# A change to a kernel

A Trainium2 kernel in raw Bass. Each change is traced through the code before it is run; then its result is given, and at the end why.

## The inputs

From the reference program:

~~~python
D_MODEL = 1024
BATCH = 1
SEQ = 256
DEPTH = 2
GRID_W = 64
CTX_LEN = 256
D_MIX = 1024
HEAD_DIM = 64
EPS = 1e-6
A_GROUPS = 4
A_WIDTH = A_GROUPS * HEAD_DIM
CHUNK = 128
B_HEADS = 8
B_KV_HEADS = 2
B_GROUP = B_HEADS // B_KV_HEADS
B_WIDTH = B_HEADS * HEAD_DIM
B_KV_WIDTH = B_KV_HEADS * HEAD_DIM
Q_BLOCK = 128
ATTN_SCALE = HEAD_DIM ** -0.5
ROPE_THETA = 10000.0
HALF_ROT = HEAD_DIM // 2
ROPE_FREQS = HALF_ROT // 2
C_HEADS = 4
C_WIDTH = C_HEADS * HEAD_DIM
M_CHUNK = 128
F_BIAS_LO = 3.0
F_BIAS_HI = 6.0
SPLIT_SIZES = (A_WIDTH, A_WIDTH, A_WIDTH,
               B_WIDTH, B_KV_WIDTH, B_KV_WIDTH, B_WIDTH,
               C_WIDTH, C_WIDTH, C_WIDTH, C_WIDTH, C_WIDTH, 4 * C_HEADS)
D_IN = 3 * A_WIDTH + 2 * B_WIDTH + 2 * B_KV_WIDTH + 5 * C_WIDTH + 4 * C_HEADS
N_MIXERS = 2
N_A_LAYERS = (DEPTH + 1) // 2
N_B_LAYERS = DEPTH // 2
ATTN_SCALE_2 = HEAD_DIM ** -0.5
A_DILATED = ((128, 1), (512, 4), (2048, 16))
A_N_GROUPS = 3
B_HEADS_2 = D_MODEL // HEAD_DIM
def setup_inputs(seed=0):
    out = dict(first_inputs(seed))
    for name, value in second_inputs(seed + 1).items():
        if name != "x":
            out[name + "_2"] = value
    return out
def setup_inputs(seed=0):
    import zlib
    import numpy as np
    out = dict(_drawn_inputs(seed))
    spreads = {}
    factors = {'b_ada': 4.506,
     'g_norm': 5.502,
     'b_s': 8.0,
     'g_q': 8.0,
     'g_k': 8.0,
     'g_head': 8.0,
     'norm_mix_2': 8.0,
     'norm_ffn_2': 4.813,
     'rel_bias_2': 4.696,
     'a_q_norm_2': 8.0,
     'a_k_norm_2': 8.0,
     'b_f_bias_2': 8.0,
     'b_q_norm_2': 8.0,
     'b_k_norm_2': 8.0,
     'router_group_b_2': 7.751,
     'router_expert_b_2': 8.0}
    for name, (base, spread) in spreads.items():
        noise = np.random.default_rng([zlib.crc32(name.encode()), seed]).standard_normal(out[name].shape)
        drawn = base * np.exp(spread * noise) if base else spread * noise
        out[name] = __import__('jax').numpy.asarray(drawn.astype(out[name].dtype))
    for name, factor in factors.items():
        out[name] = (out[name] * factor).astype(out[name].dtype)
    return out
~~~

## The kernel

This version passes the check below. Parts that the changes do not touch are left out, as marked.

~~~python
from contextlib import ExitStack
import numpy as np
import concourse.bass as bass
from concourse import mybir
F32 = mybir.dt.float32
F32R = mybir.dt.float32r
ALU = mybir.AluOpType
ACT = mybir.ActivationFunctionType
AX = mybir.AxisListType
D = 1024
KB = D // 128
T = 4
LAT = (2, 3)
# ... lines 14 to 17 left out
X_DONE = 7
D_IN = 3344
AU, AV, AZ, BQ, BK, BV, BZ, CQ, CK, CV, CO, CZ, CG = 0, 256, 512, 768, 1280, 1408, 1536, 2048, 2304, 2560, 2816, 3072, 3328
# ... lines 21 to 32 left out
HANKEL = 384
# ... lines 34 to 41 left out
def ring_items():
    items = []
# ... lines 44 to 74 left out
    items.append(("moe", 0))
    items.append(("bwf", 0))
    for c in range(6):
        chunk("bwin", 0, c * 512, c * 512 + 512)
    for n in range(2):
# ... lines 80 to 86 stand in the diff
            return es.enter_context(nc.sbuf_tensor(name, [rows, cols], F32))[:, :]
        ring = sb("ring", RING * SLOT)
        X = sb("X", T * D).rearrange("p (t d) -> p t d", t=T)
        XT = sb("XT", KB * 512).rearrange("p (k n) -> p k n", k=KB)
        p_at = nc.sbuf_base
        Pf = sb("P", T * D_IN)
        P = Pf.rearrange("p (t d) -> p t d", t=T)
# ... lines 94 to 108 left out
        K = sb("K", NK)
# ... lines 110 to 112 left out
        M1 = sb("M1", 96).rearrange("p (l s j) -> p l s j", l=2, s=2)
        M2 = sb("M2", 96).rearrange("p (l j) -> p l j", l=2)
        A1 = sb("A1", 32).rearrange("p (l s j) -> p l s j", l=2, s=2)
# ... lines 116 to 134 left out
        ps = es.enter_context(nc.psum_tensor("ps", [128, 4096], F32))[:, :]
        hankel = nc.dram_tensor("hankel", [3, 48, HANKEL], F32).ap()
        def bank(b, lo=0, hi=512):
# ... lines 138 to 142 left out
        eps = K[:, K_EPS:K_EPS + 1]
# ... lines 144 to 148 left out
        ss, rstd = sm(4), sm(4)
        nmax, rsum, rinv = sm(4), sm(4), sm(4)
        hs, hr = sm(40), sm(40)
# ... lines 152 to 157 left out
        lnm, lnv = sm(16), sm(16)
        zmax = sm(1)[0:32, :]
        sem = {}
        def S(name):
            if name not in sem:
                sem[name] = es.enter_context(nc.semaphore(name))
# ... lines 164 to 171 stand in the diff
                     "p2a", "a2p", "x_done", "scores", "nmax_s", "probs", "probs_T", "pt_dve", "pt_act", "pv",
                     "attn_out", "gate_rows", "gate_rows_sb", "yT", "yT_act", "yT_dve", "outp", "hk_ps", "hk_sb", "hk_out", "hk_in",
# ... lines 174 to 199 left out
        def dma_item(sp, n):
            it = flat[n]
            s = full[n % RING]
            if it[0] == "bwf":
                src = A["b_w_in_2"][0, :, 3072:3088].rearrange("(k p) n -> p k n", p=128)
                dst = slot(n)[:, 0:KB * 16].rearrange("p (k n) -> p k n", k=KB)
            else:
# ... lines 207 to 209 left out
                src = w[layer, half * 512:half * 512 + 512, lo:hi].rearrange("(k p) n -> p k n", p=128)
                dst = slot(n)[:, 0:4 * (hi - lo)].rearrange("p (k n) -> p k n", k=4)
            sp.dma_start(dst, src).then_inc(s, 16)
# ... lines 213 to 246 left out
        def _(sp):
            n = 0
            sp.wait_ge(S("vec_in"), 16 * 9)
            while n < len(flat):
                if flat[n][0] != "moe":
                    if n >= RING:
                        sp.wait_ge(*used(n - RING))
# ... lines 254 to 257 left out
                def pair_items(pair, free):
                    for part in range(6):
                        m = first + part
                        free(part)
                        if part < 4:
                            d4 = slot(m).rearrange("p (k w n) -> p k w n", k=4, w=2)
                            lo = (part % 2) * 512
                            for w, name in enumerate(("w_gate_2", "w_up_2")):
                                src = A[name][layer, bass.ds(pair * 2 + part // 2, 1), lo:lo + 512, :]
                                sp.dma_start(d4[:, :, w, :], src.rearrange("e (k p) n -> p (e k) n", p=128)
                                             ).then_inc(full[m % RING], 16)
                        else:
                            src = A["w_down_2"][layer, bass.ds(pair * 2 + part - 4, 1)]
                            sp.dma_start(slot(m).rearrange("p (k n) -> p k n", k=2),
                                         src.rearrange("e (k p) n -> p (e k) n", p=128)).then_inc(full[m % RING], 16)
                first = n
                pair_items(0, lambda part: sp.wait_ge(*used(first + part - RING)))
                with sp.Fori(1, N_EXP // 2) as i:
# ... lines 276 to 282 stand in the diff
        DQT = Pf[:, 0:3072].rearrange("p (a n) -> p a n", a=12)
# ... lines 284 to 310 left out
        def pool_block2(pool):
            pool.wait_ge(S("x_done"), 2)
            for pair in range(8):
                if pair >= 3:
                    pool.wait_ge(S("scores"), JOBS_BLOCK1 + 4 * (pair - 2))
                for g in range(3):
                    base = hankel[g, 16 * g + 2 * pair:16 * g + 2 * pair + 2, :]
                    src = bass.AP(tensor=base.tensor, offset=base.offset, ap=[[1, 128], [HANKEL, 2], [1, 256]])
                    pool.dma_start(HB[:, pair % 3, :, g, :], src).then_inc(S(f"hk_in_{pair % 3}"), 16)
        def act_block2(act, c, link, norm, evict, from_dve, rstd_small, attention, gate_rows_out, s_):
            def qkv(chunks):
                waiting = []
                s = 0
                def transposed():
                    dst, t, slot_ = waiting.pop()
# ... lines 326 to 328 left out
                for kind, _, dst in chunks:
                    for t in range(2):
# ... lines 331 to 341 left out
                        if kind != "v":
                            waiting.append((dst, t, s))
# ... lines 344 to 348 left out
            def moe(i, done):
                act.wait_ge(S("x_done"), done)
# ... lines 351 to 353 left out
                s_.activation(XP[:, 0], XT[:, :, 256:512], ACT.Copy).then_inc(S("x_hi"), 1)
                first = index[("moe", i, 0, 0)]
                def high(pair, m):
# ... lines 357 to 365 left out
                    s_.activation(WP[:, m % CONV, 0], slot(first + part), ACT.Copy).then_inc(S("w_hi"), 1)
# ... lines 367 to 390 left out
                gate_rows_out(1)
                high(0, 1)
                high(0, 2)
                for n in (8, 2):
                    from_dve()
                    s_.activation(R[:, 48:48 + n], R[:, 48:48 + n], ACT.Exp).then_inc(S("a2d"), 1)
# ... lines 397 to 399 left out
            act.wait_ge(S("x_done"), 3)
            norm(LAT, lambda s: A2[:, 0, 0, :], lambda s: M2[:, 0, 0:8])
            for half in range(2):
# ... lines 403 to 413 stand in the diff
                evict(FL[:, 16 * t:16 * t + 16], lambda b: b[:, 0:16])
            from_dve()
            link(s_.activation(BB[:, 0:32], BB[:, 0:32], ACT.Exp, scale=-1.0))
            s_.activation(BB[:, 0:32], BB[:, 0:32], ACT.Ln, bias=ones[:, 0:1]).then_inc(S("a2d"), 1)
# ... lines 418 to 425 stand in the diff
                dve.wait_ge(S("evict"), c.up("evict"))
# ... lines 427 to 432 stand in the diff
            def qkv(chunks, gain, before=lambda n: None):
# ... lines 434 to 448 left out
            def moe(i):
# ... lines 450 to 512 left out
                def hidden_low(pair, e):
                    for u in (2 * e, 2 * e + 1):
                        dve.wait_ge(S("moe_hT"), pair * 4 + (32 * i + u + 1))
                        h_ = slice(256 * u, 256 * u + 256)
# ... lines 517 to 542 left out
                to("x_done", ins)
            norm(LAT, lambda s: A2[:, 0, 0, :], lambda s: M2[:, 0, 0:8])
# ... lines 545 to 547 left out
                attention([3 * (t + 1) for t, _ in DJOBS[half]], [O[:, t, 64 * h:64 * h + 64] for t, h in DJOBS[half]],
                          (1, range(6 * half + 3, 6 * half + 6)))
# ... lines 550 to 560 stand in the diff
            link(tt(f, f, rows(FB, 2), ALU.add))
            to("d2a", v.scalar_tensor_tensor(BB[:, 0:32], FL, -1.0, FL, ALU.mult, ALU.max))
            from_act()
            link(v.tensor_scalar(LF, FL, 0.0, -1.0, ALU.min, ALU.mult))
            to("d2p", tt(LF, LF, BB[:, 0:32], ALU.add))
            from_pe()
            to("d2p", v.tensor_copy(NCUM, bank(6, 0, 256)[0:16, :]))
            qkv(forget_chunks(), 2)
# ... lines 569 to 576 stand in the diff
            def qkv(kind_, l, chunks, after=lambda n: None):
                waiting = []
                s = 0
                def transposes():
                    slot_ = waiting.pop()
                    from_dve()
                    if c.up("qk") > 2:
                        pe.wait_ge(S("a2p"), c.at("a2p") - 1)
                    for a in range(4):
                        ins = tp(bank(4 + slot_, 128 * a, 128 * a + 128),
# ... lines 587 to 676 left out
            for half in range(2):
# ... lines 678 to 691 left out
                def values(j, b):
                    t, h = jobs[j]
                    g, kt = (b, 0) if t == 0 else (b // 2, b % 2)
# ... lines 695 to 705 stand in the diff
                unit(lambda b: project(b, t, [n], 0, 16, 16, kk=8))
            from_dve()
# ... lines 708 to 710 left out
            from_dve()
            qkv("bwin", 0, forget_chunks())
            def scores(j, o):
# ... lines 714 to 717 left out
                mm(o[:, 0:w], ident[0:16, h:h + 1].to_broadcast([16, 128]), NCUM[:, 0:w], start=False, stop=False)
# ... lines 719 to 726 stand in the diff
        def rows(ap, n):
            return ap.unsqueeze(1).to_broadcast([ap.shape[0], n] + list(ap.shape[1:]))
        XS = Pf[:, 0:T * D].rearrange("p (t d) -> p t d", t=T)
        KD = PTf[:, 0:1024].rearrange("p (t a n) -> p t a n", t=T, a=2)
# ... lines 731 to 733 left out
        YB = [AU, AU + 128, BQ, BQ + 128, BQ + 256, BQ + 384, CO, CO + 128]
        @block.gpsimd
        def _(pool):
            nc.gpsimd.memset(RELB[32:33, :], NEG).then_inc(S("chain_pool"), 1)
            pool.dma_start(RELB[0:32, :], A["rel_bias_2"]).then_inc(S("rel_in"), 16)
# ... lines 739 to 743 left out
            for l in range(2):
                tiles = slice(0, T) if l == 0 else slice(2, T)
                for half, w in enumerate((CQ, CV)):
                    pool.wait_ge(S("bz_tanh"), 2 * l + half + 1)
                    e, x = P[:, tiles, w:w + 256], P[:, tiles, BZ + 256 * half:BZ + 256 * half + 256]
                    nc.gpsimd.tensor_scalar(e, e, 0.5, 0.5, ALU.mult, ALU.add).then_inc(S("chain_pool"), 1)
# ... lines 750 to 757 stand in the diff
            s_ = nc.scalar
            def link(ins):
                ins.then_inc(S("chain_act"), 1)
                act.wait_ge(S("chain_act"), c.up("chain_act"))
# ... lines 762 to 764 left out
            def load(dst, src):
                nonlocal n
                act.dma_start(dst, src).then_inc(S("rows_in" if n >= 9 else "vec_in"), 16)
                n += 1
            for name, at in (("c", VC), ("c_ctx", VCC), ("c_2", VC2), ("g_norm", VG), ("norm_mix_2", VNM),
                             ("norm_ffn_2", VNF), ("b_s", VBS)):
                src = A[name]
                if name == "b_s":
                    src = src.rearrange("l g p -> (l g) p")
                elif len(src.shape) == 1:
                    src = src.rearrange("(k p) -> k p", p=128)
                else:
                    src = src.rearrange("l (k p) -> (l k) p", p=128)
# ... lines 778 to 780 left out
            act.dma_start(K, A["consts"]).then_inc(S("const_in"), 16)
# ... lines 782 to 784 left out
            act.dma_start(Pf[0:33, 5000:5000 + 3 * HANKEL], A["bucket_onehot"]).then_inc(S("oh_in"), 16)
            act.wait_ge(S("vec_cols"), 1)
            s_.activation(silu_c, VA[:, 0:24], ACT.Tanh, scale=0.5).then_inc(S("silu_e"), 1)
            for l in range(2):
# ... lines 789 to 794 left out
                load(RW[:, l, :, 0:4], A["router_group_w_2"][l].rearrange("(k p) n -> p k n", p=128))
                load(RW[:, l, :, 4:20], A["router_expert_w_2"][l].rearrange("(k p) n -> p k n", p=128))
                load(WS[:, l], A["w_s"][l].rearrange("g p q -> p g q"))
            for a, name in enumerate(("a_q_norm_2", "a_k_norm_2", "b_q_norm_2", "b_k_norm_2")):
                load(G2[:, a, :], b128(A[name][0]))
            load(FB, b128(A["b_f_bias_2"][0]))
            assert n == NROWS + 9, n
            def ada_rows():
                for i in range(2):
                    act.wait_ge(S("p2a"), c.up("p2a"))
                    s_.activation(Ef[0:2, 512 * i:512 * i + 512], bank(3 + i)[0:2, :], ACT.Copy
                                  ).then_inc(S("a2p"), 1)
            def rstd_of(tiles, scratch):
                for t in tiles:
# ... lines 809 to 816 stand in the diff
                    s_.activation(XS[:, t, :], X[:, t, :], ACT.Identity, scale=rstd[:, t:t + 1]
                                  ).then_inc(S("xs"), 1)
                if mods == 1:
                    ada_rows()
                if mods:
                    act.wait_ge(S("mods_done"), mods)
                for k in range(0, KB, 2):
                    act.wait_ge(S("xs_T"), c.up("xs_T", 2) - 1)
                    for s in ((0, 1) if len(tiles) == 4 else (0,)):
                        lo, hi = (256, 512) if s == 0 else (0, 256)
                        ins = s_.activation(XT[:, k, lo:hi], bank(k, lo, hi), ACT.Identity,
                                            scale=scale(s)[:, k:k + 1], bias=shift(s)[:, k:k + 1])
                    ins.then_inc(S("xt_act"), 1)
            def evict(dst, src):
                u = c.up("evict") - 1
                act.wait_ge(S("proj"), u + 1)
                s_.activation(dst, src(bank(u % 4)), ACT.Copy).then_inc(S("evict"), 1)
            def from_dve():
                act.wait_ge(S("d2a"), c.up("d2a"))
            def tanh(dst, src, scale=0.5):
# ... lines 837 to 844 stand in the diff
                tanh(w[:, 0:n * (hi - lo)].rearrange("p (t n) -> p t n", t=n),
                     P[:, tiles[0]:tiles[0] + n, lo:hi])
            def gelu_part(tiles):
                from_dve()
                n = len(tiles)
                tanh(Ef[:, 0:n * 512], Ef[:, 0:n * 512], GELU)
            def post(l, ci, L):
                if ci == 0:
                    from_dve()
                    link(s_.activation(BB[:, 0:32], BB[:, 0:32], ACT.Exp, scale=-1.0))
                    s_.activation(BB[:, 0:32], BB[:, 0:32], ACT.Ln, bias=ones[:, 0:1]).then_inc(S("a2d"), 1)
                    silu_part(CZ, CZ + 256, L, Ef)
                elif ci == 2:
                    rstd_small(hr, hs, HD)
# ... lines 859 to 865 left out
            def attention(jobs, logs=()):
                J = len(jobs)
                for step in range(J + 1):
                    if step < J:
# ... lines 870 to 874 left out
                        s_.activation(E[:, j % 2, 0:w], ps[:, 1024 * (j % 2):1024 * (j % 2) + w], ACT.Exp,
                                      bias=nmax[:, j % 4:j % 4 + 1], accum_out=rsum[:, j % 4:j % 4 + 1]
                                      ).then_inc(S("probs"), 1)
                        if logs:
                            q, h = logs[j]
                            z = ZM[:, q, 128 * h:128 * h + 128]
                            s_.activation(z, z, ACT.Exp, bias=NMT[:, 4 * q + h:4 * q + h + 1]).then_inc(S("zm_exp"), 1)
# ... lines 882 to 892 left out
            def block1(l):
                L = list(range(T)) if l == 0 else list(LAT)
                if l == 0:
                    act.wait_ge(S("x_in"), 16 * T)
                    act.wait_ge(S("const_in"), 16)
                    act.wait_ge(S("hk_ps"), 3)
                else:
                    act.wait_ge(S("x_done"), l)
                    act.dma_start(GF, b128(A["g_final"])).then_inc(S("gf_in"), 16)
# ... lines 902 to 921 left out
                for half, w in enumerate((CQ, CV)):
                    s_.activation(P[:, L[0]:T, w:w + 256], P[:, L[0]:T, BZ + 256 * half:BZ + 256 * half + 256],
                                  ACT.Tanh, scale=0.5).then_inc(S("bz_tanh"), 1)
                from_dve()
                s_.activation(args, args, ACT.Exp).then_inc(S("a2d"), 1)
                attention([2 if t < 2 else 4 for t, _ in attention_jobs_block1(l)],
                          [(q, h) for q in range(8) if q % 4 >= 2 or l == 0 for h in range(4)])
                for j in range(4):
                    for d in range(2):
                        if j >= 2 or l == 0:
# ... lines 932 to 957 stand in the diff
            c = Count()
            v = nc.vector
            def link(ins):
                ins.then_inc(S("chain_dve"), 1)
                dve.wait_ge(S("chain_dve"), c.up("chain_dve"))
            def to(name, ins):
                ins.then_inc(S(name), 1)
                dve.wait_ge(S(name), c.up(name))
            def tt(out_, a, b, op):
                return v.tensor_tensor(out_, a, b, op)
            def ts(out_, a, s1, s2=None, op0=ALU.mult, op1=ALU.add):
                return v.tensor_scalar(out_, a, s1, s2, op0, op1) if s2 is not None else \
                    v.tensor_scalar(out_, a, s1, None, op0)
            def from_act():
                dve.wait_ge(S("a2d"), c.up("a2d"))
# ... lines 973 to 1010 left out
            def ada_cols():
                if pending:
                    kind, l, ch, a, b = pending.pop()
                    dve.wait_ge(S("ada_cols"), a + 1)
                    src = b.rearrange("p (s j) -> p s j", s=2)
# ... lines 1016 to 1021 left out
            def mods(kind, l):
                ada_cols()
                if kind == "ada":
                    for s in range(2):
                        ins = v.scalar_tensor_tensor(A1[:, l, s, :], M1[:, l, s, 8:16], 1.0,
# ... lines 1027 to 1029 left out
                else:
                    for s, (at, col) in enumerate(((VNM, 8), (VNF, 32))):
                        ins = v.scalar_tensor_tensor(A2[:, l, s, :], M2[:, l, col:col + 8], 1.0,
                                                     VA[:, at + 8 * l:at + 8 * l + 8], ALU.add, ALU.mult)
# ... lines 1034 to 1040 stand in the diff
                        lo, hi = (256, 512) if s == 0 else (0, 256)
                        ins = v.tensor_scalar(XT[:, k, lo:hi], bank(k, lo, hi), scale(s)[:, k:k + 1],
                                              shift(s)[:, k:k + 1], ALU.mult, ALU.add)
                    ins.then_inc(S("xt_dve"), 1)
            def silu_part(lo, hi, tiles, w, sigmoid=False):
                to("d2a", v.memset(gtmp[:, 0:1], 0.0))
                n = len(tiles)
                x = P[:, tiles[0]:tiles[0] + n, lo:hi]
                e = w[:, 0:n * (hi - lo)].rearrange("p (t n) -> p t n", t=n)
                from_act()
# ... lines 1051 to 1053 left out
            def gelu_part(tiles):
# ... lines 1055 to 1059 left out
                to("d2a", tt(e, e, x, ALU.mult))
                from_act()
                link(ts(e, e, 0.5, 0.5))
                link(tt(x, x, e, ALU.mult))
            def qk_norm(l):
                for t in range(T):
                    h0 = 0 if (l == 0 or t >= 2) else 8
                    x = P[:, t, BQ + 64 * h0:BV]
                    e = Ef[:, 64 * h0:640]
                    link(tt(e, x, x, ALU.mult))
# ... lines 1070 to 1075 stand in the diff
                    link(tt(x, x, bc(hr[:, 10 * t + h0:10 * t + 10], HD), ALU.mult))
                    if h0 == 0:
# ... lines 1078 to 1080 left out
                    if t >= 2:
# ... lines 1082 to 1085 left out
                        x4 = P[:, t, BQ:BV].rearrange("p (h a b f) -> p h a b f", h=10, a=2, b=2)
# ... lines 1087 to 1104 left out
                to("d2a", v.scalar_tensor_tensor(BB[:, 0:32], LF, -1.0, LF, ALU.mult, ALU.max))
                from_act()
                link(v.scalar_tensor_tensor(LF, LF, 0.0, BB[:, 0:32], ALU.min, ALU.subtract))
            def layer_norm_v(L):
                n = len(L)
                x = P[:, L[0]:L[0] + n, AV:AZ].rearrange("p t (g d) -> p t g d", g=4)
                m, s = (z[:, 0:4 * n].rearrange("p (t g) -> p t g", t=n) for z in (lnm, lnv))
# ... lines 1112 to 1114 left out
                for t in range(n):
# ... lines 1116 to 1119 left out
                    if t < n - 1:
# ... lines 1121 to 1126 stand in the diff
                if ci == 0:
# ... lines 1128 to 1136 left out
                elif ci == 5:
                    link(ts(P[:, :, CK:CV], P[:, :, CK:CV], 0.125))
                    for t in range(T):
# ... lines 1140 to 1171 left out
            def out_proj(tiles, side):
                dve.wait_ge(S("gate_rows_sb"), c.up("gate_rows_sb", len(set(side(t) for t in tiles))))
                for n in range(2):
                    for t in tiles:
# ... lines 1176 to 1178 left out
                        to("outp_used", tt(Ef[:, 0:512], bank(u % 4), GR[:, side(t), n * 512:n * 512 + 512], ALU.mult))
                        ins = tt(x, x, Ef[:, 0:512], ALU.add)
                        if (n, t) != (1, tiles[-1]):
                            link(ins)
# ... lines 1183 to 1189 stand in the diff
                    units = 4 if (l == 0 or CTX_LAST[k]) else 2
                    if k == 6:
# ... lines 1192 to 1194 left out
                        to("d2p", v.memset(gtmp[:, 0:1], 0.0))
# ... lines 1196 to 1200 left out
                to("d2p", tt(Z, LI, BB[:, 0:32], ALU.subtract))
                from_pe()
                to("d2p", v.tensor_copy(Ef[:, 0:512], bank(4)))
                n = len(L)
                from_pe()
                for g in range(4):
                    src = ps[:, 5 * 512 + g * 256:5 * 512 + g * 256 + 64 * n].rearrange("p (t d) -> p t d", t=n)
# ... lines 1208 to 1217 left out
                for q in range(8):
                    if q % 4 >= 2 or l == 0:
                        from_pe()
                        src = bank((4, 7)[q % 2]).rearrange("p (h s) -> p h s", h=4)
# ... lines 1222 to 1241 left out
                attention([2 if t < 2 else 4 for t, _ in jobs], [P[:, t, BQ + 64 * h:BQ + 64 * h + 64] for t, h in jobs],
# ... lines 1243 to 1249 left out
                x3 = P[:, L[0]:L[0] + n, CQ:CK]
                for t in range(n):
                    e = Ef[:, 0:256].rearrange("p (h d) -> p h d", h=4)
                    xt = x3[:, t].rearrange("p (h d) -> p h d", h=4)
                    link(tt(e, xt, xt, ALU.mult))
# ... lines 1255 to 1262 stand in the diff
                link(tt(x3, x3, rows(GH[:, l, :], n), ALU.mult))
                link(tt(x3, x3, P[:, L[0]:L[0] + n, CZ:CG], ALU.mult))
                y = P[:, L[0]:L[0] + n, CO:CZ]
                to("d2p", tt(y, y, x3, ALU.mult))
# ... lines 1267 to 1271 left out
            def mlstm(l):
                link(v.memset(ST, 0.0))
                for j in range(4):
# ... lines 1275 to 1278 left out
                            to("d2p", tt(VW[:, d], VX[:, tile_of(j, d)], bc(wk[:, 4 * q:4 * q + 4], 65), ALU.mult))
# ... lines 1280 to 1305 left out
                    if j < 3:
# ... lines 1307 to 1315 left out
                        to("d2p", ins)
            for ch in (0, 2):
                ada("ada", 0, ch)
                if ch == 0:
                    for g in range(3):
                        dve.wait_ge(S("hk_ps"), g + 1)
                        ins = v.tensor_copy(Qf[0:48, g * HANKEL:(g + 1) * HANKEL], bank(g, 0, HANKEL)[0:48, :])
# ... lines 1323 to 1346 stand in the diff
            c = Count()
            mm = nc.tensor.matmul
            def tp(o, i):
                n = i.shape[0]
                return nc.tensor.transpose(o, i, ident[0:n, 0:n])
            pe.wait_ge(S("const_in"), 16)
            pe.wait_ge(S("vec_in"), 16 * 9)
            tp(bank(6, 0, 80), vrows[0:80, 0:128])
            tp(bank(6, 80, 128), vrows[0:48, 128:256])
            tp(bank(6, 128, 224), vrows[0:96, 256:384]).then_inc(S("vec_T"), 1)
            pe.wait_ge(S("vec_cols"), 1)
            def ada(sides, to=None):
                a, n = c.up("ada") - 1, c.up("ada_dve")
                pe.wait_ge(S("dve_freed"), 2 * n)
                to = bank(6 + a % 2, 0, 8) if to is None else to
# ... lines 1362 to 1385 left out
            def norm(tiles, blocks=range(KB)):
                for k in blocks:
                    for t in tiles:
                        if k == 0:
                            pe.wait_ge(S("xs"), c.up("xs"))
                        ins = tp(bank(k, 128 * t, 128 * t + 128), XS[:, t, 128 * k:128 * k + 128])
                    ins.then_inc(S("xs_T"), 1)
                if k == KB - 1:
                    pe.wait_ge(S("xt_act"), c.up("xt_act", 4))
                    pe.wait_ge(S("xt_dve"), c.up("xt_dve", 4))
            def unit(fill):
                u = c.up("proj") - 1
                if u >= 4:
                    pe.wait_ge(S("evict"), u - 3)
                fill(bank(u % 4)).then_inc(S("proj"), 1)
# ... lines 1401 to 1408 left out
            def from_dve(n=1):
                pe.wait_ge(S("d2p"), c.up("d2p", n))
# ... lines 1411 to 1446 left out
            def gate_rows(cols):
                for s, col in enumerate(cols):
                    for k in range(KB):
                        ins = mm(ps[:, 2048 + 1024 * s + 128 * k:2048 + 1024 * s + 128 * k + 128],
                                 col[:, k:k + 1].to_broadcast([128, 128]), ident, start=True, stop=True)
                    ins.then_inc(S("gate_rows"), 1)
# ... lines 1453 to 1462 left out
            outp0, gate_sets = [0], [0]
            def block1(l):
# ... lines 1465 to 1497 left out
                tp(bank(7, 64, 192)[0:32, :], Z).then_inc(S("p2d"), 1)
# ... lines 1499 to 1519 left out
                for j in range(4):
# ... lines 1521 to 1541 left out
                    if emit:
                        for d in range(2):
                            t = tile_of(j, d)
                            from_dve()
                            for h in range(4):
                                ins = tp(bank(4 + d, 128 * h, 128 * h + 128), ZM[:, 4 * d + j, 128 * h:128 * h + 128])
# ... lines 1548 to 1551 left out
                        for d in range(2):
                            t = tile_of(j, d)
                            pe.wait_ge(S("a2p"), c.up("a2p"))
                            for h in range(4):
# ... lines 1556 to 1566 stand in the diff
            pe.wait_ge(S("rel_in"), 16)
            pe.wait_ge(S("chain_pool"), 1)
# ... lines 1569 to 1571 left out
            for ch in (1, 3):
                ada_rows(ch)
                if ch == 3:
                    pe.wait_ge(S("hk_sb"), 1)
# ... lines 1576 to 1589 stand in the diff
    i = np.arange(128)
    k[:, K_ID:K_ID + 128] = np.eye(128)
    k[:, K_J:K_J + 128] = np.eye(128)[::-1]
    k[:, K_U:K_U + 128] = i[:, None] <= i[None, :]
    k[:, K_L:K_L + 128] = i[:, None] >= i[None, :]
    k[:, K_MU:K_MU + 128] = np.where(i[None, :] > i[:, None], NEG, 0)
    k[:, K_ML:K_ML + 128] = np.where(i[None, :] < i[:, None], NEG, 0)
    k[:, K_ONE:K_ONE + 128] = 1
    freqs = np.float32(10000.0) ** (-np.arange(16, dtype=np.float32) / np.float32(16))
    for t in range(2):
        s = 128 * t + i
        for half, at in ((0, s // 64), (1, s % 64)):
            angle = at.astype(np.float32)[:, None] * freqs
            lo = K_COS + 64 * t + 32 * half
            k[:, lo:lo + 16] = k[:, lo + 16:lo + 32] = np.cos(angle)
            lo = K_SIN + 64 * t + 32 * half
            k[:, lo:lo + 16], k[:, lo + 16:lo + 32] = -np.sin(angle), np.sin(angle)
    k[:, K_W4:K_W4 + 4] = (4, 3, 2, 1)
    k[:, K_EPS] = EPS
    dist = 255 - np.arange(HANKEL)
    far = np.log(np.maximum(dist, 1).astype(np.float32) / np.float32(16)) / np.float32(np.log(128.0)) * np.float32(16)
    bucket = np.where(dist < 16, np.maximum(dist, 0), np.minimum(16 + far.astype(np.int32), 31))
    hot = np.zeros((33, 3 * HANKEL), np.float32)
    for g, (window, dil) in enumerate(DILATION):
        sees = (dist >= 0) & (dist <= window) & (dist % dil == 0)
        hot[np.where(sees, bucket, 32), g * HANKEL + np.arange(HANKEL)] = 1
    return k, hot
NAMES = ["x", "c", "ctx", "c_ctx", "w_ada", "b_ada", "g_norm", "w_in", "w_s", "b_s", "g_q", "g_k", "b_gates",
         "g_head", "w_out", "g_final", "c_2", "w_ada_2", "b_ada_2", "norm_mix_2", "norm_ffn_2", "rel_bias_2",
# ... lines 1619 to 1635 stand in the diff
~~~

## The check

Each version is built for the chip and then run in the instruction-level simulator with its race detector on. The run must end, and the outputs must be finite and agree with the reference within bounds. A version can fail by a data race, a semaphore race, a deadlock, NaN or inf, wrong values, a read of memory that it has not written, or a refusal by the build. The simulator fills memory that was never written with NaN and refuses most reads of bytes that still belong to an earlier tile. The race detector takes semaphore waits and drains, with what follows from them, as order. Queue order serves between TensorE's matmuls and transposes, except in the row-tile case below; on another engine it does not order a compute instruction's write after an earlier compute instruction's read, whatever the distance. It also counts as data races, when nothing orders them, two engines on one PSUM bank and 32-partition quadrant, reads included; two matmuls from different row tiles of one tiling mode into one bank and quadrant; and two Pool instructions in which different Q7 cores both read or both write the same 16 partitions, the cores being counted from each operand's start partition. A wait on an engine's compute instruction covers its earlier compute instructions. Most reads of SBUF or PSUM bytes last written under another tensor's name are refused, padding included.

## Change 1, to the kernel above

~~~diff
--- before.py
+++ after.py
@@ -80,7 +80,7 @@
         chunk("bwout", 0, n * 512, n * 512 + 512)
     items.append(("moe", 1))
     return items
-def build(nc, A, out, stop=None):
+def build(nc, A, out):
     es = ExitStack()
     with es:
         def sb(name, cols, rows=128):
@@ -164,8 +164,6 @@
             return sem[name]
         full = [S(f"slot_full_{i}") for i in range(RING)]
         items = ring_items()
-        if stop is not None:
-            items = items[:stop[1]]
         for name in ("const_in", "rows_in", "x_in", "oh_in", "chain_dve", "chain_act", "pe_freed", "dve_freed",
                      "vec_T", "vec_cols", "silu_e", "silu_done", "ada_sums", "ada_cols", "mods_done",
                      "sq_sum", "xs", "xs_T", "xt_act", "xt_dve", "proj", "evict", "a2d", "d2a", "p2d", "d2p",
@@ -276,7 +274,7 @@
                     pair_items(i, lambda part: sp.wait_ge(
                         S("w_lo"), i * 6 + (released[first + part][1] - 6)))
                 n = first + 3 * N_EXP
-            sp.wait_ge(S("x_done"), X_DONE if stop is None else stop[2])
+            sp.wait_ge(S("x_done"), X_DONE)
             for t in LAT:
                 sp.dma_start(out[0, (t - 2) * 128:(t - 1) * 128, :], X[:, t, :]).then_inc(S("out_done"), 16)
             sp.wait_ge(S("out_done"), 32)
@@ -403,11 +401,7 @@
                 qkv(dilated_chunks(half))
                 attention([3 * (t + 1) for t, _ in DJOBS[half]])
             out_rows()
-            if stop is not None and stop[0] < 6:
-                return
             moe(0, 4)
-            if stop is not None and stop[0] < 7:
-                return
             act.wait_ge(S("x_done"), 5)
             norm(LAT, lambda s: A2[:, 1, 0, :], lambda s: M2[:, 1, 0:8])
             for t in range(2):
@@ -418,8 +412,6 @@
             qkv(forget_chunks())
             attention([t + 1 for t, _ in FJOBS])
             out_rows()
-            if stop is not None and stop[0] < 8:
-                return
             moe(1, 6)
         def dve_block2(dve, c, link, to, tt, ts, from_act, from_pe, ada, ada_cols, mods, norm, attention, out_proj, v):
             def qk_unit(kind, s, gain):
@@ -427,6 +419,7 @@
                 h_ = slice(8 * s, 8 * s + 8)
                 to("d2a", v.reduce_sum(hs[:, h_], Ef[:, 512 * s:512 * s + 512].rearrange("p (h d) -> p h d", h=8), AX.X))
                 from_act()
+                link(v.reciprocal(hr[:, h_], hr[:, h_]))
                 x = PTf[:, 512 * s:512 * s + 512].rearrange("p (h d) -> p h d", h=8)
                 link(tt(x, x, bc(hr[:, h_], HD), ALU.mult))
                 to("d2p", tt(x, x, rows(G2[:, gain, :], 8), ALU.mult))
@@ -550,11 +543,7 @@
             mods("ada2", 1)
             out_proj(LAT, lambda t: 0)
             c.up("evict", 8)
-            if stop is not None and stop[0] < 6:
-                return
             moe(0)
-            if stop is not None and stop[0] < 7:
-                return
             norm(LAT, lambda s: A2[:, 1, 0, :], lambda s: M2[:, 1, 0:8])
             dve.wait_ge(S("evict"), c.up("evict", 2))
             f = FL.rearrange("p (t h) -> p t h", t=2)
@@ -569,8 +558,6 @@
             attention([t + 1 for t, _ in FJOBS], [O[:, t, 64 * h:64 * h + 64] for t, h in FJOBS])
             out_proj(LAT, lambda t: 0)
             c.up("evict", 8)
-            if stop is not None and stop[0] < 8:
-                return
             moe(1)
         def pe_block2(pe, c, mm, tp, ada, norm, unit, project, from_dve, attention, gate_rows, out_proj, gate_sets):
             gate_sets[0] = 1
@@ -695,11 +682,7 @@
                     return DV[:, kt, g, 64 * (h % 8):64 * (h % 8) + 64]
                 attention([3 * (t + 1) for t, _ in jobs], scores, values, range(6 * half + 3, 6 * half + 6))
             out_part("awout", M2[:, 0, 16:24])
-            if stop is not None and stop[0] < 6:
-                return
             moe(0)
-            if stop is not None and stop[0] < 7:
-                return
             norm(LAT)
             n = index[("bwf", 0)]
             for t in LAT:
@@ -719,8 +702,6 @@
                 return mm(o[:, 128 * t:128 * t + 128], ident, mask[0], start=False, stop=True)
             attention([t + 1 for t, _ in FJOBS], scores, lambda j, b: FV[:, b, 64 * FJOBS[j][1]:64 * FJOBS[j][1] + 64])
             out_part("bwout", M2[:, 1, 16:24])
-            if stop is not None and stop[0] < 8:
-                return
             moe(1)
         def bc(ap, *shape):
             return ap.unsqueeze(len(ap.shape)).to_broadcast(list(ap.shape) + [shape[0]])
@@ -750,8 +731,7 @@
                     chained += 1
                     pool.wait_ge(S("chain_pool"), chained)
                     nc.gpsimd.tensor_tensor(x, x, e, ALU.mult).then_inc(S("bz_silu"), 1)
-            if stop is None or stop[0] > 4:
-                pool_block2(pool)
+            pool_block2(pool)
         @block.scalar
         def _(act):
             c = Count()
@@ -809,8 +789,8 @@
                     ins = s_.activation(scratch[t], X[:, t, :], ACT.Square, accum_out=ss[:, t:t + 1])
                     link(ins)
                 a, b = tiles[0], tiles[-1] + 1
-                link(s_.activation(rstd[:, a:b], ss[:, a:b], ACT.Ln, scale=1.0 / D, bias=eps))
-                link(s_.activation(rstd[:, a:b], rstd[:, a:b], ACT.Exp, scale=-0.5))
+                s_.activation(rstd[:, a:b], ss[:, a:b], ACT.Sqrt, scale=1.0 / D, bias=eps).then_inc(S("a2d"), 1)
+                from_dve()
             def norm(tiles, scale, shift, mods=0):
                 rstd_of(tiles, {t: XS[:, t, :] for t in tiles})
                 for t in tiles:
@@ -837,8 +817,7 @@
                 s_.activation(dst, src, ACT.Tanh, scale=scale).then_inc(S("a2d"), 1)
             def rstd_small(dst, src, n):
                 from_dve()
-                link(s_.activation(dst, src, ACT.Ln, scale=1.0 / n, bias=eps))
-                s_.activation(dst, dst, ACT.Exp, scale=-0.5).then_inc(S("a2d"), 1)
+                s_.activation(dst, src, ACT.Sqrt, scale=1.0 / n, bias=eps).then_inc(S("a2d"), 1)
             def silu_part(lo, hi, tiles, w):
                 from_dve()
                 n = len(tiles)
@@ -932,26 +911,20 @@
                             act.wait_ge(S("p2a"), c.up("p2a"))
                             s_.activation(E[:, d, 0:512], bank(4 + d), ACT.Copy).then_inc(S("a2p"), 1)
                 rstd_small(hs[:, 0:16], hs[:, 0:16], HD)
+                gate_rows_out(2 if l == 0 else 1)
                 for kb in range(8):
                     evict(XT[:, kb, L[0] * 128:512], lambda b: b[:, L[0] * 128:512])
-                gate_rows_out(2 if l == 0 else 1)
             def gate_rows_out(n):
                 for s in range(n):
                     act.wait_ge(S("gate_rows"), c.up("gate_rows"))
                     s_.activation(GR[:, s, :], ps[:, 2048 + 1024 * s:3072 + 1024 * s], ACT.Copy
                                   ).then_inc(S("gate_rows_sb"), 1)
-            if stop is not None and stop[0] < 1:
-                return
             block1(0)
-            if stop is not None and stop[0] < 2:
-                return
             block1(1)
             act.wait_ge(S("x_done"), 2)
             rstd_of(LAT, {t: XS[:, t, :] for t in LAT})
             for t in LAT:
                 s_.activation(X[:, t, :], X[:, t, :], ACT.Identity, scale=rstd[:, t:t + 1]).then_inc(S("xs"), 1)
-            if stop is not None and stop[0] < 3:
-                return
             act_block2(act, c, link, norm, evict, from_dve, rstd_small, attention, gate_rows_out, s_)
         @block.vector
         def _(dve):
@@ -1034,7 +1007,13 @@
                         if s == 0:
                             link(ins)
                 to("mods_done", ins)
-            def norm(tiles, scale, shift):
+            def invert_rstd(tiles):
+                r_ = rstd[:, tiles[0]:tiles[-1] + 1]
+                from_act()
+                to("d2a", v.reciprocal(r_, r_))
+            def norm(tiles, scale, shift, invert=True):
+                if invert:
+                    invert_rstd(tiles)
                 for k in range(1, KB, 2):
                     dve.wait_ge(S("xs_T"), c.up("xs_T", 2))
                     for s in ((0, 1) if len(tiles) == 4 else (0,)):
@@ -1070,6 +1049,7 @@
                     link(v.reduce_sum(hs[:, 10 * t + h0:10 * t + 10], e.rearrange("p (h d) -> p h d", d=HD), AX.X))
                 to("d2a", v.memset(gtmp[:, 0:1], 0.0))
                 from_act()
+                link(v.reciprocal(hr, hr))
                 for t in range(T):
                     h0 = 0 if (l == 0 or t >= 2) else 8
                     x = P[:, t, BQ + 64 * h0:BV].rearrange("p (h d) -> p h d", d=HD)
@@ -1121,6 +1101,7 @@
                         link(ins)
                 to("d2a", ins)
                 from_act()
+                link(v.reciprocal(lnv, lnv))
                 for t in range(n):
                     link(tt(x[:, t], x[:, t], bc(s[:, t], HD), ALU.mult))
             def post(l, ci, L):
@@ -1183,7 +1164,7 @@
                 to("x_done", ins)
             def block1(l):
                 L = list(range(T)) if l == 0 else list(LAT)
-                norm(range(T), lambda s: A1[:, l, s, :], lambda s: M1[:, l, s, 0:8])
+                norm(range(T), lambda s: A1[:, l, s, :], lambda s: M1[:, l, s, 0:8], invert=(l == 1))
                 for k, (lo, hi) in enumerate(CHUNKS):
                     for kind, layer, ch in MODS_BEHIND[l].get(k, ()):
                         ada(kind, layer, ch)
@@ -1255,8 +1236,9 @@
                     link(v.reduce_sum(hs[:, 4 * t:4 * t + 4], e, AX.X))
                 to("d2a", v.memset(gtmp[:, 0:1], 0.0))
                 y = P[:, L[0]:L[0] + n, BQ:BK]
-                link(tt(y, y, P[:, L[0]:L[0] + n, BZ:CQ], ALU.mult))
+                to("d2p", tt(y, y, P[:, L[0]:L[0] + n, BZ:CQ], ALU.mult))
                 from_act()
+                link(v.reciprocal(hs[:, 0:4 * n], hs[:, 0:4 * n]))
                 for t in range(n):
                     xt = x3[:, t].rearrange("p (h d) -> p h d", h=4)
                     link(tt(xt, xt, bc(hs[:, 4 * t:4 * t + 4], HD), ALU.mult))
@@ -1323,24 +1305,20 @@
                         if g < 2:
                             link(ins)
                     to("hk_sb", ins)
+                    invert_rstd(range(T))
                 ada_cols()
                 pending.append(("ada", 0, ch + 1, c.up("ada") - 1, bank(3 + ch // 2, 0, 8)))
             mods("ada", 0)
             dve.wait_ge(S("rows_in"), 16 * NROWS)
             link(ts(GQK[:, :, 0:64], GQK[:, :, 0:64], 0.125))
             link(ts(G2[:, 0:4:2, :], G2[:, 0:4:2, :], 0.125))
-            if stop is not None and stop[0] < 1:
-                return
             block1(0)
-            if stop is not None and stop[0] < 2:
-                return
             block1(1)
+            invert_rstd(LAT)
             dve.wait_ge(S("xs"), 10)
             dve.wait_ge(S("gf_in"), 16)
             ins = tt(X[:, 2:4, :], X[:, 2:4, :], rows(GF, 2), ALU.mult)
             to("x_done", ins)
-            if stop is not None and stop[0] < 3:
-                return
             dve_block2(dve, c, link, to, tt, ts, from_act, from_pe, ada, ada_cols, mods, norm, attention, out_proj, v)
         @block.tensor
         def _(pe):
@@ -1556,11 +1534,13 @@
                                 ins = mm(bank(6 + d, 65 * h, 65 * h + 65), E[:, d, 128 * h:128 * h + 128],
                                          VX[:, t, h, :], start=True, stop=True)
                             ins.then_inc(S("p2d"), 1)
+                gate_sets[0] = 2 if l == 0 else 1
                 from_dve()
+                gate_rows([M1[:, l, s, 16:24] for s in range(gate_sets[0])])
                 for kb in range(8):
+                    if kb == 6:
+                        from_dve()
                     unit(lambda b: [tp(b[:, 128 * t:128 * t + 128], P[:, t, YB[kb]:YB[kb] + 128]) for t in L][-1])
-                gate_sets[0] = 2 if l == 0 else 1
-                gate_rows([M1[:, l, s, 16:24] for s in range(gate_sets[0])])
                 out_proj("wout", l, L)
             pe.wait_ge(S("silu_done"), 1)
             pe.wait_ge(S("oh_in"), 16)
@@ -1576,14 +1556,8 @@
                     norm(range(T), range(3))
                 ada(2)
                 ada_row_cols(ch)
-            if stop is not None and stop[0] < 1:
-                return
             block1(0)
-            if stop is not None and stop[0] < 2:
-                return
             block1(1)
-            if stop is not None and stop[0] < 3:
-                return
             pe_block2(pe, c, mm, tp, ada, norm, unit, project, from_dve, attention, gate_rows, out_proj, gate_sets)
 def constants():
     k = np.zeros((128, NK), np.float32)
@@ -1619,17 +1593,14 @@
          "a_w_in_2", "a_w_out_2", "a_q_norm_2", "a_k_norm_2", "b_w_in_2", "b_f_bias_2", "b_w_out_2",
          "b_q_norm_2", "b_k_norm_2", "router_group_w_2", "router_group_b_2", "router_expert_w_2",
          "router_expert_b_2", "w_gate_2", "w_up_2", "w_down_2"]
-def program(arrays, stop=None):
+def kernel(**inputs):
     from concourse import bacc
+    from concourse.bass_utils import run_bass_kernel_spmd
+    arrays = {n: np.ascontiguousarray(inputs[n]) for n in NAMES}
+    arrays["consts"], arrays["bucket_onehot"] = constants()
     nc = bacc.Bacc("TRN2", target_bir_lowering=False, num_devices=1)
     A = {n: nc.dram_tensor("in_" + n, a.shape, F32, kind="ExternalInput").ap() for n, a in arrays.items()}
     out = nc.dram_tensor("out", (1, 256, D), F32, kind="ExternalOutput").ap()
-    build(nc, A, out, stop)
-    return nc
-def kernel(**inputs):
-    from concourse.bass_utils import run_bass_kernel_spmd
-    arrays = {n: np.ascontiguousarray(inputs[n]) for n in NAMES}
-    arrays["consts"], arrays["bucket_onehot"] = constants()
-    nc = program(arrays)
+    build(nc, A, out)
     r = run_bass_kernel_spmd(nc, [{"in_" + n: a for n, a in arrays.items()}], core_ids=[0])
     return r.results[0]["out"]
~~~

### Trace

1. Hunks in order.
   - The `stop` argument goes from `build`, the ring, SP, ACT, DVE, PE and Pool. `program` is folded into `kernel`.
   - `qk_unit` gains a reciprocal on `hr[:, h_]`.
   - `pool_block2` becomes unconditional.
   - ACT `rstd_of` and `rstd_small` go from Ln and Exp to one `Sqrt`. `rstd_of` then increments `a2d` and waits for `d2a`.
   - ACT `gate_rows_out` moves ahead of the eight evictions (banks 4 to 7, `GR`).
   - DVE gains `invert_rstd`, called in `norm`, after `hk_sb`, and after `block1(1)`.
   - DVE `qk_norm` and `layer_norm_v` gain reciprocals on `hr` and `lnv`.
   - In DVE block 1's end, the BQ product goes from `link` to `to("d2p", ...)`, and `hs` gains a reciprocal.
   - PE `gate_rows` moves before the YB transposes, and a second `from_dve` is placed at kb == 6.

2. Removing `stop`. Full runs passed `stop=None`: no early return fired, SP waited for `X_DONE` = 7, and `pool_block2` ran. All printed uses are removed. Does an omitted line still name `stop`? No printed line shows one. The new `kernel` performs the same build steps, so this part changes nothing.

3. Numerics. The old form was exp(-0.5 ln(ss/n + eps)), and the new one is 1/sqrt(ss/n + eps). Each Sqrt therefore needs exactly one reciprocal.
   - `rstd`: `invert_rstd`.
   - `hr` in `post` ci == 2: `link(v.reciprocal(hr, hr))`.
   - `lnv`: `v.reciprocal(lnv, lnv)`.
   - `hs` at block 1's end: `hs[:, 0:4 * n]`.
   - `qk_unit`: `hr[:, h_]`.

   The ACT call sites for `lnv` and `qk_unit` are in omitted lines; their DVE consumers each have one reciprocal. The Trainium skill's ScalarE page advises exactly this pairing, VectorE's reciprocal with a Sqrt ACTIVATE, since the Rsqrt function is inaccurate, and allows sqrt a loose error budget with 58 ULP measured. That is small beside a tolerance check. The argument is mean square plus EPS, so it is positive.

4. Can a full-width reciprocal meet unwritten or zero entries? For l = 0, `qk_norm` sums all 40 `hs` columns, so `hr` has 40 values. For l = 1, the t < 2 heads below 8 keep older positive sums, which Sqrt turns into fresh positive values. `lnv` has 16 columns, all written at n = 4. At l = 1, columns 8 to 15 hold finite positive values from l = 0 whichever width ACT takes. `hs[:, 0:16]` at l = 1 has 0 to 7 fresh and the rest positive from earlier sums. Nothing is NaN.

5. Start-up counts and a possible deadlock. DVE's first `from_act()` on the printed path is now in `invert_rstd(range(T))`, after `hk_sb` at ch == 0. ACT in block 1(0) waits for `x_in` 64, `const_in` 16 and `hk_ps` 3, then does four linked Squares and the Sqrt: `a2d` becomes 1. Does ACT need anything later from DVE first? `ada_rows` and `mods_done` come after `xs` inside `norm`, hence after `rstd_of`. `hk_ps` 3 was already waited for by DVE before `hk_sb`. So DVE takes `a2d` 1, inverts, and sets `d2a` to 1; ACT continues to `xs`. PE's `norm` waits for `hk_sb`, then `xs`. No cycle. `invert=(l == 1)` prevents a second inversion in block 1(0).

6. Later norms. Block 1(1): ACT waits for `x_done` 1, then Squares and Sqrt; DVE's `norm` starts with `invert_rstd`. DVE already depended on `xs_T`, and hence `xs`, at that point; `rstd_of` precedes ACT's `mods_done` wait, so no loop forms. Final norm of block 1: ACT waits for `x_done` 2, sent by DVE's `out_proj`, and DVE then inverts `LAT`, columns 2 and 3. The `xs` total is 4 + 4 + 2 = 10, the value DVE waits for. Block 2's printed `norm(LAT, ...)` calls pair by default. The norm in `moe` is in omitted lines on both ACT and DVE; its call order cannot be checked.

7. Ordering of `rstd`. Sqrt follows Squares closed by `link`, which also cover the previous norm's Identity reads of `rstd`. DVE's in-place reciprocal waits for Sqrt's `a2d`. `to` waits for the reciprocal itself, and ACT reads `rstd` only after `from_dve`. The small forms use `link` before the multiply. Does the loss of the Ln link expose an access? The intermediate value it guarded no longer exists, and `from_dve()` still precedes each Sqrt. These orders hold.

8. Block 1's tail, d2p counts. DVE adds one increment, on the BQ product; PE adds one `from_dve`, at kb == 6. Both happen once per layer. kb 0 and 1 read AU, kb 2 to 5 read BQ to BQ + 511, and kb 6 and 7 read CO. The first wait covers BQ and every earlier DVE write; the second covers `y = P[..., CO:CZ]`. While PE reads columns 0 to 255 and 768 to 1279, DVE writes CQ (2048 to 2303) and CO (2816 to 3071): disjoint.

9. PSUM for the early `gate_rows`. It writes banks 4 and 5 for s = 0 and 6 and 7 for s = 1. Their previous readers are ACT's copy of `bank(4 + d)`, for which PE waits with `a2p`, and DVE's reads of banks 6 and 7 in mlstm, issued before the BQ `d2p`. A wait on that instruction covers earlier DVE work. Does DVE read PSUM between the two `d2p` increments? The printed lines show the reciprocal and products in SBUF only. Units use banks 0 to 3, so ACT's copy of banks 4 to 7 meets no PE write there. M1's gate columns cannot be filled between the two products either: no `ada_cols` stands there.

10. Deadlock in the tail? ACT: `rstd_small` needs the `d2a` from the memset, then waits for `gate_rows`, then evicts. PE: first `d2p`, both gate sets, kb 0 to 3, then kb 4 onward with evictions, and kb 6 after the last `d2p`. DVE needs only ACT's `a2d`, issued before ACT waits for `gate_rows`. At l = 0 ACT needs two gate sets, and PE issues both without waiting for evictions. All advance. `GR` is written earlier than before; the prior layer's reads precede the BQ `d2p`, so those are ordered. Any aliasing of `GR` or `XT` lies in omitted lines.

11. Weighing. Counts balance, and each Sqrt seen has one inverse. The riskiest new access is PE's early write of banks 4 to 7, closed by `to("d2p", tt(y, y, P[:, L[0]:L[0] + n, BZ:CQ], ALU.mult))` together with the `a2p` waits. What remains is the hidden norm in `moe`. The forecast is a pass.

Verdict before the run: it passes the check (chance of passing: 87 in 100).

### Result

The version passed the check.

## Why change 1 passed

A near version failed with a data race:

~~~text
PsumBankConflict: PSUM bank conflict (core 0): PE WRITE(ps) and the earlier DVE READ(ps) both use PSUM bank 6, partitions 0-31, and nothing orders them: the earlier instruction is DVE instruction #586 and engine PE is only synchronized with DVE instructions through #584.
Prior Instruction I-3507 : DVE TensorTensor wait:S[chain_dve]>=407 out=[dt.float32@PT_set:[[1536, 128], [1, 260]]] in=[dt.float32@PT_set:[[1536, 128], [1, 260]], dt.float32@ps_set+3072:[[4096, 128], [1, 260]]] op=AluOpType.add  update:S[chain_dve]++1
[cut]
~~~

From that version to this one (the hunks that bear on the fault; 16 others are left out):

~~~diff
--- before.py
+++ after.py
@@ -1569,7 +1536,8 @@
                             ins.then_inc(S("p2d"), 1)
                 gate_sets[0] = 2 if l == 0 else 1
+                from_dve()
                 gate_rows([M1[:, l, s, 16:24] for s in range(gate_sets[0])])
                 for kb in range(8):
-                    if kb in (0, 6):
+                    if kb == 6:
                         from_dve()
                     unit(lambda b: [tp(b[:, 128 * t:128 * t + 128], P[:, t, YB[kb]:YB[kb] + 128]) for t in L][-1])
~~~

The riskiest edit is PE's early `gate_rows`. For l == 0 it has two sets, and `ps[:, 2048 + 1024 * s + 128 * k...` with s = 1 writes banks 6 and 7. DVE has been reading those banks in `mlstm`, and TensorE's queue does not order a write after a DVE read.

In the new code PE runs `from_dve()` directly before `gate_rows`. That wait is met by the new `to("d2p", tt(y, y, P[:, L[0]:L[0] + n, BZ:CQ], ALU.mult))`. By the check's rule, a wait on a compute instruction covers that engine's earlier compute instructions, so the `mlstm` reads are finished. The earlier kernel had `from_dve()` before the transposes and `gate_rows` after them.

The near version kept the early `gate_rows` but placed the wait after it, under `if kb in (0, 6)`. Its message shows a PE write against DVE instruction #586 on bank 6, with PE synchronized only through #584. That instruction is an add reading `ps_set+3072`, 260 columns wide: element 3072 is where bank 6 starts, and 260 is four heads of 65. The PE writer is not named; likely it is `gate_rows` at s = 1.

The check counts two engines on one bank and quadrant as a race, reads included. The Trainium skill's PSUM page says trn2 raises `PSUM_COLLISION` when two engines do meet there.

The trace in hindsight. The forecast was right. Step 9 decided it: it took up banks 6 and 7, DVE's `mlstm` reads and the BQ `d2p`, and the near version failed on bank 6 with that wait placed after `gate_rows`.

Step 4 is false in "keep older positive sums". At l = 0 the tail writes `hs[:, 0:16]` in place by Sqrt and then reciprocal, so at l = 1 columns 0 to 7 and 10 to 15 hold inverse roots; of those stale heads only 16 and 17 can still be sums. They remain positive, so the conclusion stands.

Step 7 is false in "`from_dve()` still precedes each Sqrt": that holds in `rstd_small`, but in `rstd_of` the new `from_dve()` comes after the Sqrt. There the linked Squares order the Sqrt, as the same step says earlier, so its conclusion stands.

Steps 3, 6 and 10 left the hidden call sites for `lnv`, `qk_unit` and the `moe` norm, and the aliasing of `GR` and `XT`, open; the pass settles them for the simulator.

To carry over. When a PSUM write is moved earlier on PE, check that the wait covering the last DVE or ACT reads of those banks moves ahead of it too, for every set the write issues.
